# A change to a kernel

A Trainium2 kernel in raw Bass. Each change is traced through the code before it is run; then its result is given, and at the end why.

## The inputs

From the reference program:

~~~python
D_MODEL = 1024
BATCH = 1
SEQ = 512
DEPTH = 2
CTX_LEN = 256
GRID_W = 64
N_BRANCH = 4
BRANCH_W = D_MODEL // N_BRANCH
MLA_HEADS = 4
MLA_NOPE = 64
MLA_ROPE = 32
MLA_V = 64
MLA_Q_LORA = 256
MLA_KV_LORA = 128
ML_HEADS = 4
ML_DH = 64
ML_CONV = 3
ML_CHUNK = 64
GLA_HEADS = 4
GLA_DK = 32
GLA_DV = 64
GLA_RANK = 16
GLA_TAU = 16.0
GLA_CHUNK = 64
DIFF_HEADS = 4
DIFF_DQK = 32
DIFF_DV = 64
ROPE_DIM = 32
ROPE_BASE = 10000.0
Q_BLOCK = 128
N_EXPERTS = 16
EC_CAPACITY = 2
EXPERT_FF = 1408
NEG_BIG = -1e30
EPS = 1e-6
MLA_COLS = (MLA_Q_LORA, MLA_KV_LORA, MLA_ROPE)
ML_COLS = (2 * ML_HEADS * ML_DH, ML_HEADS * ML_DH, ML_HEADS * ML_DH, 2 * ML_HEADS, 2 * ML_HEADS)
GLA_COLS = (GLA_HEADS * GLA_DK, GLA_HEADS * GLA_DK, GLA_HEADS * GLA_DV, GLA_HEADS * GLA_DV, 2 * GLA_RANK)
DIFF_COLS = (DIFF_HEADS * 2 * DIFF_DQK, DIFF_HEADS * 2 * DIFF_DQK, DIFF_HEADS * DIFF_DV)
MIXER_COLS = (sum(MLA_COLS), sum(ML_COLS), sum(GLA_COLS), sum(DIFF_COLS))
N_IN = sum(MIXER_COLS)
~~~

The reference program's inputs, by name, type and shape:

~~~text
x: float32 [1, 512, 1024]
c: float32 [1, 1024]
ctx: float32 [1, 256, 1024]
c_ctx: float32 [1024]
w_ada: float32 [2, 1024, 6144]
b_ada: float32 [2, 6144]
g_mix_pre: float32 [2, 1024]
g_mix_post: float32 [2, 1024]
g_ffn_pre: float32 [2, 1024]
g_ffn_post: float32 [2, 1024]
w_in: float32 [2, 1024, 3024]
g_q_lat: float32 [2, 256]
w_uq: float32 [2, 256, 384]
g_kv_lat: float32 [2, 128]
w_ukv: float32 [2, 128, 512]
w_conv: float32 [2, 3, 512]
b_conv: float32 [2, 512]
b_igate: float32 [2, 2, 4]
b_fgate: float32 [2, 2, 4]
g_mlstm_out: float32 [2, 256]
w_alpha2: float32 [2, 2, 16, 128]
b_alpha: float32 [2, 2, 128]
g_gla_out: float32 [2, 256]
diff_lambda: float32 [2, 4, 32]
g_diff_out: float32 [2, 256]
w_branch: float32 [2, 4, 256, 1024]
w_gate: float32 [2, 1024, 4096]
b_gate: float32 [2, 4096]
w_out: float32 [2, 1024, 1024]
w_router: float32 [2, 1024, 16]
w_e_gate: float32 [2, 16, 1024, 1408]
w_e_up: float32 [2, 16, 1024, 1408]
w_e_down: float32 [2, 16, 1408, 1024]
~~~

## The kernel

This version passes the check below. Parts that the changes do not touch are left out, as marked.

~~~python
import math
from contextlib import ExitStack
import numpy as np
import concourse.bass as bass
from concourse import mybir
F32 = mybir.dt.float32
ALU = mybir.AluOpType
AF = mybir.ActivationFunctionType
AX = mybir.AxisListType
P = 128
D = 1024
KD = D // P
CTX, LAT = 256, 512
T = CTX + LAT
NT = T // P
CT = CTX // P
DEPTH = 2
NE = 16
FF = 1408
NF = FF // P
CAP_L, CAP_C = 2 * LAT // NE, 2 * CTX // NE
CAPS = CAP_L + CAP_C
EPS = 1e-6
NEG_BIG = -1e30
SLOTS = 3
# ... lines 26 to 31 stand in the diff
    ada = [f"ada{q}" for q in range(ADA_FIRST, ADA_ALL)] if L == 0 else []
    return (["mla0"] + ada + ["ml0", "ml1", "mg00", "mg01", "gl0", "gl1", "mg10", "mg11", "df0", "df1"]
            + ["mg20", "mg21", "mg30", "mg31", "wo0", "wo1"])
PIECE = {(0, f"ada{_q}"): _q for _q in range(ADA_FIRST)}
N_IN, N_EXP = [ADA_FIRST], []
for _L in range(DEPTH):
# ... lines 38 to 44 stand in the diff
         ("g_diff", 2), ("w_router", 128), ("lam", 128), ("b_i", 1), ("b_f", 1),
         ("w_alpha", 256), ("w_uq", 768), ("w_ukv", 512)]
PK = {}
# ... lines 48 to 51 left out
PACK_W = _at
# ... lines 53 to 63 left out
def constants():
    c = np.zeros((P, CONST_W), np.float32)
    def put(name, a):
# ... lines 67 to 71 left out
    same = (s // 64) == (t // 64)
# ... lines 73 to 89 left out
        self.eng, self.sems, self.own = eng, sems, own
        self.n, self.k, self.per, self.e = {}, {}, {}, None
# ... lines 92 to 100 left out
    def nth(self, name, by=1):
        return self.value(name, by)
    def begin(self, e, per):
        self.e, self.per, self.k = e, per, {}
# ... lines 105 to 108 left out
def hybrid_layers(nc, I, out, stop=None):
    ctx = ExitStack()
    with ctx:
        def sb(name, cols):
            return ctx.enter_context(nc.sbuf_tensor(name, [P, cols], F32))
        X = sb("X", NT * D)[:, :].rearrange("p (t d) -> p t d", t=NT)
        HT = sb("HT", KD * T)[:, :].rearrange("p (k t) -> p k t", k=KD)
        YTr = sb("YT", 8 * T)[:, :]
        ring = sb("ring", SLOTS * SLOT)
        const = sb("const", CONST_W)
        packs = sb("pack", PACK_W)
        small = sb("small", 660 + KD * 32 + 96)
# ... lines 121 to 127 left out
        idx = ctx.enter_context(nc.sbuf_tensor("idx", [P, 2], mybir.dt.uint32))
# ... lines 129 to 133 left out
        psum = ctx.enter_context(nc.psum_tensor("psum", [P, 4096], F32))
        banks = [psum[:, i * 512:(i + 1) * 512] for i in range(8)]
# ... lines 136 to 138 left out
        def pk(name):
            s, w = PK[name]
            return packs[:, s:s + w]
# ... lines 142 to 154 stand in the diff
                l, p = divmod(int(name[3:]), PIECES_ADA)
                return 512, I["w_ada"][l, p]
            if name[:2] == "mg":
                c0 = int(name[2]) * D + int(name[3]) * 512
                return 512, I["w_gate"][L, :, c0:c0 + 512]
            if name[:2] == "wo":
                c0 = int(name[2]) * 512
                return 512, I["w_out"][L, :, c0:c0 + 512]
            i = ("mla0", "ml0", "ml1", "gl0", "gl1", "df0", "df1").index(name)
            c0 = sum(W_IN_SPLIT[:i])
            return W_IN_SPLIT[i], I["w_in"][L, :, c0:c0 + W_IN_SPLIT[i]]
        EXP_W = (512, 512, 512, 512, 384, 384)
        EXP_DOWN = (4, 4, 3)
        def slot(n, w=512, k=KD):
            s = (n % SLOTS) * SLOT
# ... lines 170 to 175 stand in the diff
            return 16 * (n // SLOTS + 1)
        marks = {}
        rings = {"a": [(0, (0, 1, 2, 6, 7))], "d": [(0, (3, 4, 5))], "g": [(0, (6, 7))], "t": [(0, (6, 7))]}
        def ring_bank(kind, n):
            start, of = [r for r in rings[kind] if r[0] <= n][-1]
            return banks[of[(n - start) % len(of)]]
        def score_bank(maps, i):
            if maps == 2:
                return psum[:, 0:2048].rearrange("p (m t) -> p m t", m=2)
            at = (0, 6)[i % 2]
            return psum[:, at * 512:at * 512 + T].unsqueeze(1)
        def segs(L, queries=False):
# ... lines 188 to 215 left out
        def area(start, cols):
            assert start + cols <= WORK_W, (start, cols)
            return work[:, start:start + cols]
        def views(spec):
            at, d = 0, {}
# ... lines 221 to 291 left out
        e_ys = area(7 * D, 1024)
        e_xs = area(14 * D, KD * CAPS).rearrange("p (k j) -> p k j", k=KD)
        e_hidT = area(14 * D + KD * CAPS, NF * CAPS).rearrange("p (f j) -> p f j", f=NF)
        xr = X.rearrange("p t d -> p (t d)")
        e_affT, e_wk, e_mk, e_cu = (xr[:, i * T:(i + 1) * T] for i in range(4))
        e_sel = xr[:, 0:NT * CAPS].rearrange("p (t j) -> p t j", t=NT)
        e_ta = xr[:, NT * CAPS:NT * (CAPS + 2)].rearrange("p (t c) -> p t c", t=NT)
# ... lines 299 to 304 stand in the diff
        n_xn = xr[:, 4096:6144].rearrange("p (j n) -> p j n", j=2)
        turns = list(range(CT, NT)) + list(range(CT))
        s_cs = small[:, 0:16].rearrange("p (k j) -> p k j", k=KD)
        s_sc = small[:, 660:660 + KD * 32].rearrange("p (k j) -> p k j", k=KD)
# ... lines 309 to 324 left out
        s_soft = small[:, 412:424].rearrange("p (i t) -> p i t", i=2)
        s_lat = small[:, 412:424].rearrange("p (i t) -> p i t", i=2)
        s_top = small[:, 424:488].rearrange("p (i c) -> p i c", i=8)
        s_cnt = small[:, 488:492]
# ... lines 329 to 335 stand in the diff
            return [(P, 0, n - 256)] + ([(64, n - 256, 256)] if n < 512 else [])
        block = ctx.enter_context(nc.Block())
# ... lines 338 to 340 left out
        def _(pe):
            c = Order(pe, sems, None)
            st = {"a": 0, "d": 0, "g": 0, "s": 0, "t": 0, "unit": 0}
            def job(kind):
                n = st[kind]
                start, of = rings[kind][-1]
                if n - start >= len(of):
                    pe.wait_ge(sems[kind + "_free"], n - len(of) + 1)
                st[kind] = n + 1
                return ring_bank(kind, n)
            def ring(kind, of):
# ... lines 352 to 358 left out
            def stir(kind, n):
                start, of = rings[kind][-1]
# ... lines 361 to 398 left out
            def ada_rows(q):
# ... lines 400 to 403 left out
                for k in range(KD):
                    at = 32 * (k % 4)
# ... lines 406 to 472 left out
                    pe.wait_ge(sems["pack_in"], PACK_ALL[0])
# ... lines 474 to 537 left out
                def turn(i, it):
                    pe.wait_ge(sems["att_p"], c.nth("att_p"))
                    if maps == 2:
                        pe.wait_ge(sems["att_a"], c.nth("att_a"))
                    keys = range(sum(n for _, n in key_pieces(it[1])) // P)
                    for first in range(0, len(keys), 4):
                        transpose_tiles("d", lambda t: p(it, i % 2)[:, t * P:(t + 1) * P], keys[first:first + 4])
                    marks[("T", L, maps, it)] = st["d"]
# ... lines 546 to 787 left out
            def moe(L):
                pe.wait_ge(sems["aff"], c.nth("aff"))
# ... lines 790 to 802 left out
                pe.wait_ge(sems["d_free"], st["d"])
                pe.wait_ge(sems["t_free"], st["t"])
# ... lines 805 to 824 stand in the diff
                    def wpiece(i):
                        n = n0 + i
                        pe.wait_ge(sems[f"w_in{n % SLOTS}"], (e * 3 + (n // SLOTS + 1)) * 16)
                    def gate_up(g):
                        for u in range(2):
# ... lines 830 to 908 stand in the diff
            for L in range(DEPTH):
                SEG, QS, QT = segs(L), segs(L, True), qtiles(L)
                if L:
                    pe.wait_ge(sems["pack_in"], PACK_ALL[L])
# ... lines 913 to 938 left out
        def _(act):
            c = Order(act, sems, "act_order")
            st = {"unit": 0}
            def do(*a, **kw):
                c.seq(act.activation(*a, **kw))
            def copy(dst, src):
                c.seq(act.activation(dst, src, AF.Copy))
# ... lines 946 to 1036 left out
                    act.wait_ge(sems["pack_in"], PACK_ALL[0])
# ... lines 1038 to 1218 left out
            def merge(L):
# ... lines 1220 to 1223 left out
                for x, t in enumerate(QT):
# ... lines 1225 to 1234 left out
                    act.wait_ge(sems["x_new"], c.nth("x_new"))
# ... lines 1236 to 1239 left out
            def rows(row):
# ... lines 1241 to 1247 left out
            def moe(L):
                act.wait_ge(sems["rt_max"], c.nth("rt_max"))
                do(e_aff[:, QT[0]:NT, :], e_aff[:, QT[0]:NT, :], AF.Exp)
                act.sem_inc(sems["rt_exp"], 1)
                cap = CAPS if len(QS) == 2 else CAP_L
# ... lines 1253 to 1262 stand in the diff
                def turned(g):
                    act.wait_ge(sems["hid_t"], c.nth("hid_t"))
# ... lines 1265 to 1285 stand in the diff
                    c.e = None
                c.finish_loop(NE)
                rows(e_row)
                n, more = len(QT), L + 1 < DEPTH
                order = turns if more else QT
                for x in range(n + 2 * more):
                    if x < n:
                        t = order[x]
                        act.wait_ge(sems[f"f_back{t}"], c.nth(f"f_back{t}", 16))
# ... lines 1295 to 1297 left out
                    if more and 1 <= x <= n:
                        act.wait_ge(sems["x_new"], c.nth("x_new"))
# ... lines 1300 to 1309 left out
            act.wait_ge(sems["const_in"], 16)
            act.wait_ge(sems["x_in"], 48)
            for L in range(DEPTH):
                SEG, QS, QT = segs(L), segs(L, True), qtiles(L)
                if L:
                    act.wait_ge(sems["pack_in"], PACK_ALL[L])
# ... lines 1316 to 1328 left out
                    act.wait_ge(sems["amod"], 1)
# ... lines 1330 to 1337 left out
        def _(dve):
            c = Order(dve, sems, "dve_order")
# ... lines 1340 to 1343 left out
            def tt(o_, a, b, op):
                S(dve.tensor_tensor(o_, a, b, op))
            def ts(o_, a, s1, op0, s2=None, op1=None):
                if op1 is None:
                    S(dve.tensor_scalar(o_, a, s1, None, op0))
                else:
                    S(dve.tensor_scalar(o_, a, s1, s2, op0, op1))
            def copy(o_, a):
                S(dve.tensor_copy(o_, a))
# ... lines 1353 to 1393 left out
                dve.sem_inc(sems["x_new"], 1)
# ... lines 1395 to 1752 left out
            def route(L):
# ... lines 1754 to 1766 left out
                dve.sem_inc(sems["aff"], 1)
# ... lines 1768 to 1772 left out
                for off, n in QS:
# ... lines 1774 to 1785 left out
                    one = ones[0:NE, 0:1].to_broadcast([NE, n])
# ... lines 1787 to 1796 left out
            def moe(L):
                route(L)
                t0, nq = QT[0], len(QT)
# ... lines 1800 to 1806 stand in the diff
                    for off, n in QS:
                        a, b = off // P, (off + n) // P
                        w0, cp = (0, CAP_L) if off else (CAP_L, CAP_C)
                        tt(e_sel[:, a:b, w0:w0 + cp], cc("iota")[:, 0:cp].unsqueeze(1).to_broadcast([P, b - a, cp]),
                           s_pc[:, 0, a:b].unsqueeze(2).to_broadcast([P, b - a, cp]), ALU.is_equal)
# ... lines 1812 to 1823 stand in the diff
                    for off, n in QS:
# ... lines 1825 to 1831 stand in the diff
                    dve.sem_inc(sems["xs"], 1)
                def hidden(g):
# ... lines 1834 to 1870 stand in the diff
                    c.e = None
                c.finish_loop(NE - 1)
                expert(NE - 1, True)
                diagonals(1, e_diag)
                n, more = len(QT), L + 1 < DEPTH
                if more:
                    dve.wait_ge(sems["pack_in"], PACK_ALL[L + 1])
# ... lines 1878 to 1880 left out
                dve.wait_ge(sems["grow"], c.nth("grow", len(QS)))
# ... lines 1882 to 1893 left out
            dve.wait_ge(sems["const_in"], 16)
            S(dve.memset(s_sc, 0.0))
            dve.sem_inc(sems["sc_zero"], 1)
            dve.wait_ge(sems["x_in"], 48)
            S(dve.memset(s_hs, 1.0))
            S(dve.memset(s_ms, 1.0))
            for L in range(DEPTH):
                SEG, QS, QT = segs(L), segs(L, True), qtiles(L)
                if L == 0:
                    dve.wait_ge(sems["pack_in"], 16)
# ... lines 1904 to 1907 left out
                    dve.sem_inc(sems["amod"], 1)
# ... lines 1909 to 1915 left out
                    dve.wait_ge(sems["const_in"], 32)
                    dve.wait_ge(sems["pack_in"], PACK_ALL[0])
# ... lines 1918 to 1924 left out
        def _(pool):
            c = Order(pool, sems, "pool_order")
            def moe(L):
# ... lines 1928 to 1938 left out
                    pool.wait_ge(sems["idx_next"], c.nth("idx_next"))
                    pool.nop(nofuse=True)
                    pool.indirect_dma_start(e_rows[0:cap, :], None, xn_rows[L][:, :],
                                            bass.IndirectOffsetOnAxis(idx[0:cap, 0:1], 0)).then_inc(sems["rows_in"], 16)
                def scatter():
                    pool.wait_ge(sems["idx_now"], c.nth("idx_now"))
                    pool.wait_ge(sems["ys_a"], c.nth("ys_a"))
                    pool.wait_ge(sems["ys_d"], c.nth("ys_d"))
                    pool.nop(nofuse=True)
                    pool.indirect_dma_start(f_rows[L][:, :], bass.IndirectOffsetOnAxis(idx[0:cap, 1:2], 0), e_ys[0:cap, :], None,
                                            compute_op=ALU.add).then_inc(sems["scat"], 16)
                    pool.wait_ge(sems["scat"], c.nth("scat", 16))
                    pool.sem_inc(sems["put"], 1)
                if L == 0:
                    pool.sem_inc(sems["put"], 1)
# ... lines 1954 to 1957 left out
                per = {"idx_next": 1, "rows_t": 1, "idx_now": 1, "ys_a": 1, "ys_d": 1, "scat": 16}
                with pool.Fori(0, NE - 1) as e:
                    c.begin(e, per)
                    pool.wait_ge(sems["rows_t"], c.nth("rows_t"))
# ... lines 1962 to 1971 left out
                        pool.wait_ge(sems["x_new"], NT + i + 1)
# ... lines 1973 to 1996 left out
        def need(eng, n):
            if n in piece_done:
# ... lines 1999 to 2008 stand in the diff
            sp.dma_start(const[:, 0:CONST_FIRST], I["const"][:, 0:CONST_FIRST]).then_inc(sems["const_in"], 16)
            sp.dma_start(packs[:, 0:PACK_FIRST], I["pack"][0][:, 0:PACK_FIRST]).then_inc(sems["pack_in"], 16)
            sp.dma_start(X[:, CT:NT, :], I["x"][0].rearrange("(t p) d -> p t d", p=P)).then_inc(sems["x_in"], 16)
            sp.dma_start(X[:, 0:CT, :], I["ctx"][0].rearrange("(t p) d -> p t d", p=P)).then_inc(sems["x_in"], 16)
# ... lines 2013 to 2019 stand in the diff
                else:
                    sp.dma_start(slot(n, w), src.rearrange("(k p) n -> p k n", p=P)).then_inc(w_in[n % SLOTS], 16)
            def stream_branch(L, n_, half):
                m = 2 * n_ + half
# ... lines 2024 to 2030 left out
            for L in range(DEPTH):
                for name in layer_pieces(L):
                    stream(L, name)
                    if name == "mla0" and L == 0:
                        sp.dma_start(packs[:, PACK_FIRST:], I["pack"][0][:, PACK_FIRST:]).then_inc(sems["pack_in"], 16)
                        sp.dma_start(const[:, CONST_FIRST:], I["const"][:, CONST_FIRST:]).then_inc(sems["const_in"], 16)
                    if name[:2] == "mg":
                        stream_branch(L, int(name[2]), int(name[3]))
                    if name == "wo0":
                        sp.wait_ge(sems["branch_done"], 4 * (L + 1))
                        if L == 0:
                            sp.dma_start(o_x[:, CT:NT, :], I["x"][0].rearrange("(t p) d -> p t d", p=P)).then_inc(sems["x_back"], 16)
                            sp.dma_start(o_x[:, 0:CT, :], I["ctx"][0].rearrange("(t p) d -> p t d", p=P)).then_inc(sems["x_back"], 16)
                        else:
                            sp.wait_ge(sems["x_saved"], 16 * (LAT // P))
                            sp.dma_start(o_x[:, CT:NT, :], x_rows.rearrange("(t p) d -> p t d", p=P)).then_inc(sems["x_back"], 16)
                n0 = N_EXP[L]
                def piece(e, i):
                    if i < 6:
                        s = (i // 2) * 512
                        src = I[("w_e_gate", "w_e_up")[i % 2]][L, e, s * D:(s + EXP_W[i]) * D].rearrange("(p x) -> p x", p=P)
                        sp.dma_start(run(n0 + i, KD * EXP_W[i]), src).then_inc(sems[f"w_in{(n0 + i) % SLOTS}"], 16)
                    else:
                        r = (i - 6) * 512
                        kk = EXP_DOWN[i - 6]
                        src = I["w_e_down"][L, e, r * D:(r + kk * P) * D].rearrange("(p x) -> p x", p=P)
                        sp.dma_start(run(n0 + i, kk * D), src).then_inc(sems[f"w_in{(n0 + i) % SLOTS}"], 16)
                def freed(e, i):
                    i -= SLOTS
# ... lines 2060 to 2081 stand in the diff
                sp.dma_start(out[0, i * P:(i + 1) * P, :], o_x[:, t, :]).then_inc(sems["out_done"], 16)
            sp.wait_ge(sems["out_done"], 16 * (LAT // P))
def key_pieces(t):
    return [(0, CTX)] if t < CT else [(0, 512), (512, T - 512)]
def ml_tiles(L, d, j):
    first = CT if L == DEPTH - 1 else 0
    if d == 0:
        ts = range(j, NT)
    elif j < CT:
        ts = list(range(0, j + 1)) + list(range(CT, NT))
    else:
        ts = range(CT, j + 1)
    return [t for t in ts if t >= first]
def ml_runs(L, d, j):
    runs = []
# ... lines 2097 to 2113 left out
def pack_layer(I, L):
    p = np.zeros((P, PACK_W), np.float32)
    def put(name, a):
# ... lines 2117 to 2139 left out
    L = w.shape[0]
# ... lines 2141 to 2152 left out
def column_pieces(w):
    L, E, d, f = w.shape
    rows = w.reshape(L, E, d // P, P, f)
    return np.concatenate([rows[..., s:s + 512].transpose(0, 1, 3, 2, 4).reshape(L, E, -1) for s in range(0, f, 512)], -1)
def row_pieces(w):
# ... lines 2158 to 2163 stand in the diff
    I = {k: np.ascontiguousarray(v) for k, v in inputs.items()}
    cs = np.stack([_cols(I["c"][0], 8), _cols(I["c_ctx"], 8)], -1).reshape(P, 16)
    arrays = {
        "x": I["x"], "ctx": I["ctx"], "cs": np.ascontiguousarray(cs), "const": constants(),
        "pack": np.stack([pack_layer(I, L) for L in range(DEPTH)]), "w_in": order_w_in(I["w_in"]),
    }
    for n in ("w_branch", "w_gate", "w_out"):
        arrays[n] = I[n]
# ... lines 2172 to 2179 stand in the diff
    hybrid_layers(nc, aps, out)
    r = run(nc, [{f"in_{n}": a for n, a in arrays.items()}], core_ids=[0])
    return r.results[0]["out_x"]
~~~

## The check

Each version is built for the chip and then run in the instruction-level simulator with its race detector on. The run must end, and the outputs must be finite and agree with the reference within bounds. A version can fail by a data race, a semaphore race, a deadlock, NaN or inf, wrong values, a read of memory that it has not written, or a refusal by the build. The simulator fills memory that was never written with NaN and refuses most reads of bytes that still belong to an earlier tile. The race detector takes semaphore waits and drains, with what follows from them, as order. Queue order serves between TensorE's matmuls and transposes, except in the row-tile case below; on another engine it does not order a compute instruction's write after an earlier compute instruction's read, whatever the distance. It also counts as data races, when nothing orders them, two engines on one PSUM bank and 32-partition quadrant, reads included; two matmuls from different row tiles of one tiling mode into one bank and quadrant; and two Pool instructions in which different Q7 cores both read or both write the same 16 partitions, the cores being counted from each operand's start partition. A wait on an engine's compute instruction covers its earlier compute instructions. Most reads of SBUF or PSUM bytes last written under another tensor's name are refused, padding included.

## Change 1, to the kernel above

~~~diff
--- before.py
+++ after.py
@@ -26,6 +26,15 @@
 SLOT = KD * 512
 PIECES_ADA = 12
 PIECES_EXP = 9
+SUBS = 4
+SUB = SLOTS * SLOT // SUBS
+PIECES_K = 12
+GU = (8, 6)
+YS = (4, 3)
+FF_HALF = FF // 2
+DOWN_K = ((3, 9, 4), (10, 0, 6), (1, 7, 2), (8, 5))
+LAT_AT = {3: 0, 9: 64, 4: 128, 10: 192, 0: 256, 6: 320, 1: 384, 7: 448, 2: 512, 8: 576, 5: 640}
+CTX_AT = {3: 704, 0: 736, 9: 768, 6: 800, 4: 832, 1: 864, 10: 896, 7: 928, 5: 960, 2: 992, 8: 1056}
 ADA_FIRST = 4
 ADA_ALL = DEPTH * PIECES_ADA
 def layer_pieces(L):
@@ -38,7 +47,7 @@
     for _i, _name in enumerate(layer_pieces(_L)):
         PIECE[_L, _name] = N_IN[_L] + _i
     N_EXP.append(N_IN[_L] + len(layer_pieces(_L)))
-    N_IN.append(N_EXP[_L] + PIECES_EXP * NE)
+    N_IN.append(N_EXP[_L])
 W_IN_SPLIT = (456, 512, 512, 304, 512, 512, 256)
 _PACK = [("g_mix_pre", 8), ("g_ffn_pre", 8), ("g_mix_post", 8), ("g_ffn_post", 8), ("b_ada", 48), ("b_gate", 32),
          ("g_q", 2), ("g_kv", 1), ("w_conv", 12), ("b_conv", 4), ("b_alpha", 2), ("g_ml", 2), ("g_gla", 2),
@@ -142,13 +151,13 @@
         ident, ones = cc("ident"), cc("ones")
         names = ["dve_order", "act_order", "pool_order", "a_done", "a_free", "d_done", "d_free", "x_free", "row_free", "pv_done",
                  "g_done", "g_free", "s_done", "s_free", "t_done", "t_free", "wbr0", "wbr1", "x_saved", "x_back", "ml_stored", "ml_bc0", "ml_bc1", "ml_bc2", "ml_bc3",
-                 "const_in", "pack_in", "x_in", "w_in0", "w_in1", "w_in2", "out_done", "x_new", "amod",
+                 "const_in", "pack_in", "x_in", "w_in0", "w_in1", "w_in2", "we_in0", "we_in1", "we_in2", "we_in3", "out_done", "x_new", "amod",
                  "silc", "sc_zero", "mod", "mrow", "ssq", "ms", "rt", "xn", "mla_q", "mla_c", "mla_kr", "mla_r", "mla_n", "mla_tm", "mla_kv", "mla_rope",
                  "att_max", "att_p", "att_a", "hs_ms", "hs_rt", "branch_done", "y_ready", "ml_raw", "ml_conv", "ml_qk", "ml_x",
                  "ml_l", "ml_m", "ml_e", "ml_rows", "ml_w", "ml_mask", "ml_s", "gl_in", "gl_x", "gl_l", "gl_g", "gl_e",
                  "gl_ops", "gl_att", "gl_state", "lam_p", "lam_e", "gate", "mg_sum", "yo", "diag", "grow",
                  "rt_max", "rt_exp", "aff", "pos", "sel", "chosen", "idx_next", "idx_now", "xn_stored", "zeros", "zeroed",
-                 "rows_in", "rows_t", "xs", "gu", "silu", "hid", "hid_t", "hid_f", "ys", "ys_a", "ys_d", "scat", "put"] + [f"f_back{t}" for t in range(NT)]
+                 "rows_in", "rows_t", "xs", "gu", "up", "silu", "hid", "hid_t", "hid_f", "ys", "ys_a", "ys_d", "scat", "put"] + [f"f_back{t}" for t in range(NT)]
         sems = {n: ctx.enter_context(nc.semaphore(n)) for n in names}
         def source(L, name):
             if name[:3] == "ada":
@@ -170,6 +179,9 @@
             return ring[:, s:s + k * w].rearrange("p (k n) -> p k n", k=k)
         def run(n, cols):
             s = (n % SLOTS) * SLOT
+            return ring[:, s:s + cols]
+        def sub(i, cols):
+            s = ((i + 2) % SUBS) * SUB
             return ring[:, s:s + cols]
         w_in = [sems[f"w_in{i}"] for i in range(SLOTS)]
         def landings(n):
@@ -299,6 +311,10 @@
         e_rows = xr[:, NT * (CAPS + 2):NT * (CAPS + 2) + D]
         e_hid = xr[:, 4 * T:4 * T + FF]
         e_sg = xr[:, 4 * T + FF:4 * T + FF + 1024].rearrange("p (b n) -> p b n", b=2)
+        k_hid = xr[:, 4 * T:4 * T + 2 * FF_HALF - 320]
+        k_sg = xr[:, 4 * T + 1088:4 * T + 2176]
+        k_hidT = area(14 * D + KD * CAPS, 1088)
+        k_cut = ((0, 0, 352), (1, 352, 704), (2, 704, 1088))
         e_row = xr[:, 0:2048].rearrange("p (j n) -> p j n", j=2)
         e_diag = xr[:, 2048:4096].rearrange("p (j k c) -> p j k c", j=2, k=KD)
         facc = YTr.rearrange("p (t d) -> p t d", t=NT)
@@ -329,7 +345,7 @@
         s_pc = small[:, 492:504].rearrange("p (i t) -> p i t", i=2)
         s_mrow = area(WORK_W - 1024, 1024).rearrange("p (b n) -> p b n", b=2)
         s_l = small[:, 512:640]
-        s_sel = small[:, 504:506]
+        s_sel = small[:, 504:508].rearrange("p (i g) -> p i g", i=2)
         def parts(n, cap):
             if cap != 64:
                 return [(cap, 0, n)]
@@ -805,20 +821,24 @@
                 cap = CAPS if len(QS) == 2 else CAP_L
                 two = cap == 64
                 n0 = N_EXP[L]
+                picked = banks[5][:, 0:4] if two else banks[7][:, 256:260]
+                turned = 2 if two else 3
                 def choose():
                     pe.wait_ge(sems["sel"], c.nth("sel"))
-                    for t in QT:
-                        ins = pe.matmul(banks[5][0:cap, 0:2], e_sel[:, t, 0:cap], e_ta[:, t, :], start=(t == QT[0]), stop=(t == QT[-1]))
-                    if two:
-                        for t in QT:
-                            ins = pe.matmul(banks[5][64:64 + cap, 0:2], e_sel[:, t, 0:cap], e_ta[:, t, :],
-                                            start=(t == QT[0]), stop=(t == QT[-1]))
+                    for t in range(CT, NT):
+                        for lo in (0, 64):
+                            ins = pe.matmul(picked[lo:lo + CAP_L, 0:2], e_sel[:, t, 0:CAP_L], e_ta[:, t, :],
+                                            start=(t == CT), stop=(t == NT - 1))
+                    for t in range(0 if two else CT):
+                        for q in range(4):
+                            ins = pe.matmul(picked[32 * q:32 * q + CAP_C, 2:4], e_sel[:, t, CAP_L:CAPS], e_ta[:, t, :],
+                                            start=(t == 0), stop=(t == CT - 1))
                     ins.then_inc(sems["chosen"], 1)
                 def turn_rows():
                     pe.wait_ge(sems["rows_in"], c.nth("rows_in", 16))
                     pe.nop(nofuse=True)
                     for k in range(KD):
-                        ins = pe.transpose(banks[2 + k // 4][:, (k % 4) * cap:(k % 4 + 1) * cap], e_rows[0:cap, k * P:(k + 1) * P],
+                        ins = pe.transpose(banks[turned + k // 4][:, (k % 4) * cap:(k % 4 + 1) * cap], e_rows[0:cap, k * P:(k + 1) * P],
                                            ident[0:cap, 0:cap])
                     ins.then_inc(sems["rows_t"], 1)
                 def expert(e, last):
@@ -830,79 +850,142 @@
                             wpiece(2 * g + u)
                             n = EXP_W[2 * g + u]
                             w = slot(n0 + 2 * g + u, n)
-                            for k in range(KD if two else 0):
+                            for k in range(KD):
                                 b = banks[(0, 2, 0)[g] + u]
                                 pe.matmul(b[0:64, 0:256], e_xs[:, k, 0:64], w[:, k, 0:256], start=(k == 0), stop=(k == KD - 1))
                                 ins = pe.matmul(b[64:128, 0:n - 256], e_xs[:, k, 0:64], w[:, k, 256:n],
                                                 start=(k == 0), stop=(k == KD - 1))
-                            for f in range(0 if two else n // P):
-                                b = banks[(0, 2, 0)[g] + u]
-                                for k in range(KD):
-                                    for half in range(2):
-                                        lo, c0 = 64 * half, f * P + 64 * half
-                                        ins = pe.matmul(b[lo:lo + 64, f * cap:(f + 1) * cap], w[:, k, c0:c0 + 64], e_xs[:, k, 0:cap],
-                                                        start=(k == 0), stop=(k == KD - 1))
                             ins.then_inc(sems["gu"], 1)
                     def turn_hidden(g):
                         pe.wait_ge(sems["hid"], c.nth("hid"))
                         pe.nop(nofuse=True)
                         b = banks[(4, 5, 4)[g]]
-                        for j in range(2 if two else 0):
+                        for j in range(2):
                             rows = P if 4 * g + 2 + j < NF else 64
                             ins = pe.transpose(b[:, j * P:j * P + rows], e_hid[0:rows, 512 * g + j * P:512 * g + (j + 1) * P],
                                                ident[0:rows, 0:rows])
                         ins.then_inc(sems["hid_t"], 1)
                     def down(i):
-                        if two or i == 2:
-                            pe.wait_ge(sems["hid_f"], c.nth("hid_f"))
+                        pe.wait_ge(sems["hid_f"], c.nth("hid_f"))
                         wpiece(6 + i)
                         kk = EXP_DOWN[i]
                         w = slot(n0 + 6 + i, 1024, kk)
                         for k in range(kk):
                             f = 4 * i + k
-                            at = 4 * i + ((0, 2, 1, 3)[k] if two else k)
+                            at = 4 * i + (0, 2, 1, 3)[k]
                             for half in range(2):
-                                lo = 64 * half if two else 0
-                                ins = pe.matmul(banks[6 + half][lo:lo + cap, :], e_hidT[:, at, 0:cap], w[:, k, half * 512:half * 512 + 512],
-                                                start=(f == 0), stop=(f == NF - 1))
+                                lo = 64 * half
+                                ins = pe.matmul(banks[6 + half][lo:lo + CAP_L, :], e_hidT[:, at, 0:CAP_L],
+                                                w[:, k, half * 512:half * 512 + 512], start=(f == 0), stop=(f == NF - 1))
                         ins.then_inc(sems["ys"], 1)
                     pe.wait_ge(sems["xs"], c.nth("xs"))
                     gate_up(0)
                     if not last:
                         choose()
                     gate_up(1)
-                    if two:
-                        turn_hidden(0)
-                    else:
-                        pe.wait_ge(sems["hid_f"], c.nth("hid_f"))
+                    turn_hidden(0)
                     gate_up(2)
                     if not last:
                         pe.wait_ge(sems["idx_next"], c.nth("idx_next"))
-                    if two:
-                        turn_hidden(1)
-                    else:
-                        pe.wait_ge(sems["hid_f"], c.nth("hid_f"))
+                    turn_hidden(1)
                     if not last:
                         turn_rows()
                     pe.wait_ge(sems["ys_a"], c.nth("ys_a"))
                     pe.wait_ge(sems["ys_d"], c.nth("ys_d"))
                     down(0)
-                    if two:
-                        turn_hidden(2)
+                    turn_hidden(2)
                     down(1)
                     down(2)
+                def expert_both(e, last):
+                    def wpiece(i):
+                        pe.wait_ge(sems[f"we_in{(i + 2) % SUBS}"], (e * 3 + (i // SUBS + 1)) * 16)
+                    def product(i, b):
+                        wpiece(i)
+                        w = sub(i, 2 * FF).rearrange("p (k n) -> p k n", k=2)
+                        for j in range(2):
+                            k = 2 * (i % 4) + j
+                            on = {"start": k == 0, "stop": k == KD - 1}
+                            for x, c0, c1 in k_cut[0:2]:
+                                for half in range(2):
+                                    lo = 64 * half
+                                    ins = pe.matmul(banks[b + x][lo:lo + CAP_L, 0:352], e_xs[:, k, 0:CAP_L],
+                                                    w[:, j, half * FF_HALF + c0:half * FF_HALF + c1], **on)
+                                if k == KD - 1 and b:
+                                    ins.then_inc(sems["up"], 1)
+                            for q in range(4):
+                                s = (q // 2) * FF_HALF + (q % 2) * 320
+                                ins = pe.matmul(banks[b + 2][32 * q:32 * q + CAP_C, 0:384], e_xs[:, k, CAP_L:CAPS],
+                                                w[:, j, s:s + 384], **on)
+                        ins.then_inc(sems["gu"], 1)
+                    def turn_hidden():
+                        def turn(b, at, hid, lo, hi, r0=0, r1=P):
+                            return pe.transpose(banks[b][0:hi - lo, at:at + r1 - r0], hid[r0:r1, lo:hi], ident[r0:r1, r0:r1])
+                        def turn_high(b, at, hid, lo, r0, r1):
+                            return pe.matmul(banks[b][64:128, at:at + r1 - r0], hid[r0:r1, lo:lo + 64], ident[r0:r1, r0:r1],
+                                             start=True, stop=True)
+                        lat, ctx_ = k_hid[:, 0:FF_HALF], k_hid[:, FF_HALF:FF_HALF + 384]
+                        pe.wait_ge(sems["hid"], c.nth("hid"))
+                        pe.nop(nofuse=True)
+                        turn(0, 0, lat, 0, 128)
+                        turn(0, 128, lat, 128, 256)
+                        pe.wait_ge(sems["hid"], c.nth("hid"))
+                        pe.nop(nofuse=True)
+                        turn(0, 256, lat, 320, 448)
+                        turn(0, 384, lat, 448, 576).then_inc(sems["hid_t"], 1)
+                        turn(1, 0, lat, 576, 704)
+                        turn(1, 128, lat, 256, 320, 0, 64)
+                        turn_high(1, 128, lat, 256, 64, P)
+                        pe.wait_ge(sems["hid"], c.nth("hid"))
+                        pe.nop(nofuse=True)
+                        turn(1, 192, ctx_, 0, 128)
+                        turn(1, 320, ctx_, 128, 256).then_inc(sems["hid_t"], 1)
+                        turn(2, 0, ctx_, 256, 384)
+                        turn_high(2, 0, ctx_, 256, 64, 96).then_inc(sems["hid_t"], 1)
+                    def down(i):
+                        wpiece(2 * KD // 2 + i)
+                        w = sub(2 * KD // 2 + i, len(DOWN_K[i]) * D).rearrange("p (k n) -> p k n", n=D)
+                        for j, f in enumerate(DOWN_K[i]):
+                            on = {"start": (i, j) == (0, 0), "stop": f == DOWN_K[-1][-1]}
+                            for half in range(2):
+                                lo = 64 * half
+                                pe.matmul(banks[6][lo:lo + CAP_L, :], k_hidT[:, LAT_AT[f]:LAT_AT[f] + CAP_L],
+                                          w[:, j, half * 512:half * 512 + 512], **on)
+                        for j, f in enumerate(DOWN_K[i]):
+                            on = {"start": (i, j) == (0, 0), "stop": f == DOWN_K[-1][-1]}
+                            for q in range(4):
+                                ins = pe.matmul(banks[7][32 * q:32 * q + CAP_C, 0:256], k_hidT[:, CTX_AT[f]:CTX_AT[f] + CAP_C],
+                                                w[:, j, q * 256:q * 256 + 256], **on)
+                        ins.then_inc(sems["ys"], 1)
+                    pe.wait_ge(sems["xs"], c.nth("xs"))
+                    product(0, 0)
+                    pe.wait_ge(sems["ys_a"], c.nth("ys_a"))
+                    pe.wait_ge(sems["ys_d"], c.nth("ys_d"))
+                    if not last:
+                        choose()
+                    for i in range(1, 4):
+                        product(i, 0)
+                    for i in range(4, 8):
+                        product(i, 3)
+                    turn_hidden()
+                    if not last:
+                        pe.wait_ge(sems["idx_next"], c.nth("idx_next"))
+                        turn_rows()
+                    pe.wait_ge(sems["hid_f"], c.nth("hid_f", 3))
+                    for i in range(4):
+                        down(i)
                 choose()
                 stir_bank(banks[0], 14)
                 turn_rows()
                 stir_bank(banks[0], 5)
                 pe.wait_ge(sems["idx_next"], c.nth("idx_next"))
-                per = {"xs": 1, "sel": 1, "idx_next": 1, "rows_in": 16, "ys_a": 1, "ys_d": 1, "hid_f": 3} | ({"hid": 3} if two else {})
+                per = {"xs": 1, "sel": 1, "idx_next": 1, "rows_in": 16, "ys_a": 1, "ys_d": 1, "hid_f": 3, "hid": 3}
+                one = expert if two else expert_both
                 with pe.Fori(0, NE - 1) as e:
                     c.begin(e, per)
-                    expert(e, False)
+                    one(e, False)
                     c.e = None
                 c.finish_loop(NE - 1)
-                expert(NE - 1, True)
+                one(NE - 1, True)
                 pe.wait_ge(sems["ys_a"], c.nth("ys_a"))
                 pe.wait_ge(sems["ys_d"], c.nth("ys_d"))
             pe.wait_ge(sems["const_in"], 16)
@@ -1253,10 +1336,7 @@
                 def hidden(g):
                     act.wait_ge(sems["gu"], c.nth("gu"))
                     n = EXP_W[2 * g]
-                    if cap != 64:
-                        m = (n // P) * cap
-                        do(e_sg[:, g % 2, 0:m], banks[(0, 2, 0)[g]][:, 0:m], AF.Silu)
-                    for rows, c0, c1 in parts(n, cap) if cap == 64 else ():
+                    for rows, c0, c1 in parts(n, cap):
                         do(e_sg[0:rows, g % 2, c0:c1], banks[(0, 2, 0)[g]][0:rows, c0:c1], AF.Silu)
                     act.sem_inc(sems["silu"], 1)
                     c.nth("gu")
@@ -1265,21 +1345,35 @@
                     n = min(4, NF - 4 * g)
                     copy(e_hidT[:, 4 * g:4 * g + n, 0:cap], banks[(4, 5, 4)[g]][:, 0:n * cap].rearrange("p (f j) -> p f j", f=n))
                     act.sem_inc(sems["hid_f"], 1)
+                def hidden_both():
+                    act.wait_ge(sems["gu"], c.nth("gu", 4))
+                    for x, c0, c1 in k_cut:
+                        do(k_sg[:, c0:c1], banks[x][:, 0:c1 - c0], AF.Silu)
+                        act.sem_inc(sems["silu"], 1)
+                    c.nth("gu", 4)
+                    for x, c0, c1 in ((0, 0, 512), (1, 512, 960), (2, 960, 1088)):
+                        act.wait_ge(sems["hid_t"], c.nth("hid_t"))
+                        copy(k_hidT[:, c0:c1], banks[x][:, 0:c1 - c0])
+                        act.sem_inc(sems["hid_f"], 1)
                 def expert():
-                    hidden(0)
-                    hidden(1)
                     if cap == 64:
+                        hidden(0)
+                        hidden(1)
                         turned(0)
-                    hidden(2)
-                    if cap == 64:
+                        hidden(2)
                         turned(1)
                         turned(2)
+                    else:
+                        hidden_both()
                     act.wait_ge(sems["idx_now"], c.nth("idx_now"))
-                    act.wait_ge(sems["ys"], c.nth("ys", 3))
-                    do(e_ys[0:cap, 0:512], banks[6][0:cap, :], AF.Copy, scale=s_sel[0:cap, 1:2])
+                    act.wait_ge(sems["ys"], c.nth("ys", YS[L]))
+                    do(e_ys[0:CAP_L, 0:512], banks[6][0:CAP_L, :], AF.Copy, scale=s_sel[0:CAP_L, 1, 0:1])
+                    for q in range(2 if cap != 64 else 0):
+                        do(e_ys[CAP_L:CAPS, 256 * q:256 * q + 256], banks[7][32 * q:32 * q + CAP_C, 0:256], AF.Copy,
+                           scale=s_sel[32 * q:32 * q + CAP_C, 1, 1:2])
                     act.sem_inc(sems["ys_a"], 1)
                 act.sem_inc(sems["ys_a"], 1)
-                per = {"gu": 6, "idx_now": 1, "ys": 3, "act_order": 4 + 4 * (cap == 64)} | ({"hid_t": 3} if cap == 64 else {})
+                per = {"gu": GU[L], "idx_now": 1, "ys": YS[L], "act_order": 8 if cap == 64 else 9, "hid_t": 3}
                 with act.Fori(0, NE) as e:
                     c.begin(e, per)
                     expert()
@@ -1800,7 +1894,8 @@
                 S(dve.memset(e_sel, 0.0))
                 ts(e_ta[:, :, 0], cc("tokens"), -float(first_row[L]), ALU.add)
                 cap = CAPS if len(QS) == 2 else CAP_L
-                both = P if cap == 64 else cap
+                picked = banks[5][:, 0:4] if cap == 64 else banks[7][:, 256:260]
+                turned = 2 if cap == 64 else 3
                 def select(e):
                     copy(s_pc[:, 0, t0:NT], e_pos[:, t0:NT, bass.ds(e, 1)].squeeze(2))
                     copy(e_ta[:, t0:NT, 1], e_aff[:, t0:NT, bass.ds(e, 1)].squeeze(2))
@@ -1812,12 +1907,16 @@
                     dve.sem_inc(sems["sel"], 1)
                 def next_chosen():
                     dve.wait_ge(sems["chosen"], c.nth("chosen"))
-                    copy(idx[0:cap, 0:1], banks[5][0:cap, 0:1])
-                    copy(s_sel[0:both, 0:1], banks[5][0:both, 1:2])
+                    copy(idx[0:CAP_L, 0:1], picked[0:CAP_L, 0:1])
+                    if cap != 64:
+                        copy(idx[CAP_L:CAPS, 0:1], picked[CAP_L:CAPS, 2:3])
+                        copy(s_sel[:, 0, :], picked.rearrange("p (g c) -> p g c", g=2)[:, :, 1])
+                    else:
+                        copy(s_sel[:, 0, 0:1], picked[:, 1:2])
                     dve.sem_inc(sems["idx_next"], 1)
                 def now_chosen():
                     copy(idx[0:cap, 1:2], idx[0:cap, 0:1])
-                    copy(s_sel[0:both, 1:2], s_sel[0:both, 0:1])
+                    copy(s_sel[:, 1, 0:1 + (cap != 64)], s_sel[:, 0, 0:1 + (cap != 64)])
                     dve.sem_inc(sems["idx_now"], 1)
                 def tokens():
                     dve.wait_ge(sems["rows_t"], c.nth("rows_t"))
@@ -1825,7 +1924,7 @@
                         j, at, cp = (0, 0, CAP_L) if off else (1, CAP_L, CAP_C)
                         for q in range(2):
                             tt(e_xs[:, 4 * q:4 * q + 4, at:at + cp],
-                               banks[2 + q][:, 0:4 * cap].rearrange("p (k j) -> p k j", k=4)[:, :, at:at + cp],
+                               banks[turned + q][:, 0:4 * cap].rearrange("p (k j) -> p k j", k=4)[:, :, at:at + cp],
                                s_A[:, 1, j, 4 * q:4 * q + 4].unsqueeze(2).to_broadcast([P, 4, cp]), ALU.mult)
                         x = e_xs[:, :, at:at + cp]
                         tt(x, x, s_B[:, 1, j, :].unsqueeze(2).to_broadcast([P, KD, cp]), ALU.add)
@@ -1834,37 +1933,47 @@
                     dve.wait_ge(sems["silu"], c.nth("silu"))
                     dve.wait_ge(sems["gu"], c.nth("gu", 2))
                     n = EXP_W[2 * g]
-                    if cap != 64:
-                        f = n // P
-                        tt(e_hidT[:, 4 * g:4 * g + f, 0:cap], e_sg[:, g % 2, 0:f * cap].rearrange("p (f j) -> p f j", f=f),
-                           banks[(0, 2, 0)[g] + 1][:, 0:f * cap].rearrange("p (f j) -> p f j", f=f), ALU.mult)
-                        dve.sem_inc(sems["hid_f"], 1)
-                    for rows, c0, c1 in parts(n, cap) if cap == 64 else ():
+                    for rows, c0, c1 in parts(n, cap):
                         tt(e_hid[0:rows, 512 * g + c0:512 * g + c1], e_sg[0:rows, g % 2, c0:c1],
                            banks[(0, 2, 0)[g] + 1][0:rows, c0:c1], ALU.mult)
-                    if cap == 64:
+                    dve.sem_inc(sems["hid"], 1)
+                def hidden_both():
+                    for x, c0, c1 in k_cut:
+                        dve.wait_ge(sems["silu"], c.nth("silu"))
+                        if x < 2:
+                            dve.wait_ge(sems["up"], c.nth("up"))
+                        else:
+                            dve.wait_ge(sems["gu"], c.nth("gu", 8))
+                        tt(k_hid[:, c0:c1], k_sg[:, c0:c1], banks[3 + x][:, 0:c1 - c0], ALU.mult)
                         dve.sem_inc(sems["hid"], 1)
                 def expert(e, last):
                     if not last:
                         select(e + 1)
-                    hidden(0)
+                    if cap == 64:
+                        hidden(0)
                     dve.wait_ge(sems["put"], c.nth("put"))
                     now_chosen()
                     if not last:
                         next_chosen()
-                    hidden(1)
-                    hidden(2)
+                    if cap == 64:
+                        hidden(1)
+                        hidden(2)
+                    else:
+                        hidden_both()
                     if not last:
                         tokens()
-                    dve.wait_ge(sems["ys"], c.nth("ys", 3))
-                    ts(e_ys[0:cap, 512:1024], banks[7][both - cap:both, :], s_sel[both - cap:both, 1:2], ALU.mult)
+                    dve.wait_ge(sems["ys"], c.nth("ys", YS[L]))
+                    ts(e_ys[0:CAP_L, 512:1024], banks[7 if cap == 64 else 6][64:64 + CAP_L, :], s_sel[64:64 + CAP_L, 1, 0:1], ALU.mult)
+                    for q in range(2, 4 if cap != 64 else 2):
+                        ts(e_ys[CAP_L:CAPS, 256 * q:256 * q + 256], banks[7][32 * q:32 * q + CAP_C, 0:256],
+                           s_sel[32 * q:32 * q + CAP_C, 1, 1:2], ALU.mult)
                     dve.sem_inc(sems["ys_d"], 1)
                 select(0)
                 next_chosen()
                 tokens()
                 dve.sem_inc(sems["ys_d"], 1)
-                per = {"silu": 3, "gu": 6, "chosen": 1, "rows_t": 1, "ys": 3, "put": 1,
-                       "dve_order": 2 + len(QS) + 2 + 3 + (cap == 64) + 3 * len(QS) + 1 + 2}
+                per = {"silu": 3, "gu": GU[L], "chosen": 1, "rows_t": 1, "ys": YS[L], "put": 1, **({} if cap == 64 else {"up": 2}),
+                       "dve_order": 2 + len(QS) + 2 + 3 + (cap == 64) + 3 * len(QS) + 1 + 2 + 3 * (cap != 64)}
                 with dve.Fori(0, NE - 1) as e:
                     c.begin(e, per)
                     expert(e, False)
@@ -1999,10 +2108,7 @@
                 name, v = piece_done[n]
                 eng.wait_ge(sems[name], v)
             else:
-                L = max(L for L in range(DEPTH) if N_EXP[L] <= n)
-                i = n - (N_IN[L + 1] - SLOTS)
-                assert 0 <= i < SLOTS
-                eng.wait_ge(sems["ys"], (L + 1) * NE * 3 - (SLOTS - 1 - i))
+                raise KeyError(n)
         @block.sync
         def _(sp):
             sp.dma_start(s_cs, I["cs"].rearrange("p (k j) -> p k j", k=KD)).then_inc(sems["x_in"], 16)
@@ -2013,7 +2119,9 @@
             def stream(L, name):
                 n = PIECE[L, name]
                 w, src = source(L, name)
-                if n >= SLOTS:
+                if L and n < N_IN[L] + SLOTS:
+                    sp.wait_ge(sems["ys"], YS[0] * NE - (2 if n == N_IN[L] else 0))
+                elif n >= SLOTS:
                     need(sp, n - SLOTS)
                 if name[:3] == "ada":
                     sp.dma_start(run(n, KD * w), src).then_inc(w_in[n % SLOTS], 16)
@@ -2060,22 +2168,51 @@
                     if i < 0:
                         i, e = i + PIECES_EXP, e - 1
                     if i < 6:
-                        sp.wait_ge(sems["gu"], e * 6 + (L * NE * 6 + i + 1))
+                        sp.wait_ge(sems["gu"], e * 6 + (L * NE * GU[0] + i + 1))
                     else:
-                        sp.wait_ge(sems["ys"], e * 3 + (L * NE * 3 + i - 6 + 1))
-                for i in range(PIECES_EXP):
-                    if i < SLOTS:
+                        sp.wait_ge(sems["ys"], e * 3 + (L * NE * YS[0] + i - 6 + 1))
+                def piece_both(e, i):
+                    if i < 8:
+                        cols, s = 2 * FF, (i % 4) * 2 * FF * P
+                        src = I[("w_e_gate", "w_e_up")[i // 4]]
+                    else:
+                        cols, s = len(DOWN_K[i - 8]) * D, 3 * (i - 8) * D * P
+                        src = I["w_e_down"]
+                    sp.dma_start(sub(i, cols), src[L, e, s:s + cols * P].rearrange("(p x) -> p x", p=P)
+                                 ).then_inc(sems[f"we_in{(i + 2) % SUBS}"], 16)
+                def freed_both(e, i):
+                    i -= SUBS
+                    if i < 0:
+                        sp.wait_ge(sems["ys"], (e - 1) * 4 + (i + 5))
+                    elif i < 8:
+                        sp.wait_ge(sems["gu"], e * 8 + (i + 1))
+                    else:
+                        sp.wait_ge(sems["ys"], e * 4 + (i - 8 + 1))
+                if L == 0:
+                    for i in range(SLOTS):
                         need(sp, n0 + i - SLOTS)
-                    else:
-                        freed(0, i)
-                    piece(0, i)
-                    if i == SLOTS - 1 and L + 1 < DEPTH:
-                        sp.wait_ge(sems["aff"], L + 1)
-                        sp.dma_start(packs[:, :], I["pack"][L + 1]).then_inc(sems["pack_in"], 16)
-                with sp.Fori(1, NE) as e:
+                    for i in range(PIECES_K):
+                        if i >= SUBS:
+                            freed_both(0, i)
+                        piece_both(0, i)
+                        if i == SUBS - 1:
+                            sp.wait_ge(sems["aff"], L + 1)
+                            sp.dma_start(packs[:, :], I["pack"][L + 1]).then_inc(sems["pack_in"], 16)
+                    with sp.Fori(1, NE) as e:
+                        for i in range(PIECES_K):
+                            freed_both(e, i)
+                            piece_both(e, i)
+                else:
                     for i in range(PIECES_EXP):
-                        freed(e, i)
-                        piece(e, i)
+                        if i < SLOTS:
+                            need(sp, n0 + i - SLOTS)
+                        else:
+                            freed(0, i)
+                        piece(0, i)
+                    with sp.Fori(1, NE) as e:
+                        for i in range(PIECES_EXP):
+                            freed(e, i)
+                            piece(e, i)
             last = sum(2 * len(qtiles(L)) for L in range(DEPTH)) - LAT // P
             for i, t in enumerate(range(CT, NT)):
                 sp.wait_ge(sems["x_new"], last + i + 1)
@@ -2158,6 +2295,15 @@
     L, E, f, d = w.shape
     return np.concatenate([w[:, :, r:r + 512].reshape(L, E, -1, P, d).transpose(0, 1, 3, 2, 4).reshape(L, E, -1)
                            for r in range(0, f, 512)], -1)
+def row_pairs(w):
+    E, d, f = w.shape
+    at = lambda a, b: list(range(a * P, b * P))
+    cols = (at(3, 5) + at(5, 6)[:64] + at(0, 3) + at(9, 11) + at(5, 6)[64:] + at(6, 9))
+    return w[:, :, cols].reshape(E, d // (2 * P), 2, P, f).transpose(0, 1, 3, 2, 4).reshape(E, -1)
+def row_triples(w):
+    E, f, d = w.shape
+    rows = w.reshape(E, NF, P, d)
+    return np.concatenate([rows[:, list(of)].transpose(0, 2, 1, 3).reshape(E, -1) for of in DOWN_K], -1)
 def kernel(**inputs):
     import concourse.bacc as bacc
     from concourse.bass_utils import run_bass_kernel_spmd as run
@@ -2172,8 +2318,8 @@
     arrays["w_ada"] = np.ascontiguousarray(
         I["w_ada"].reshape(DEPTH, KD, P, PIECES_ADA, 512).transpose(0, 3, 2, 1, 4).reshape(DEPTH, PIECES_ADA, P, KD * 512))
     for n in ("w_e_gate", "w_e_up"):
-        arrays[n] = column_pieces(I[n])
-    arrays["w_e_down"] = row_pieces(I["w_e_down"])
+        arrays[n] = np.concatenate([row_pairs(I[n][0])[None], column_pieces(I[n][1:])])
+    arrays["w_e_down"] = np.concatenate([row_triples(I["w_e_down"][0])[None], row_pieces(I["w_e_down"][1:])])
     nc = bacc.Bacc("TRN2", target_bir_lowering=False, num_devices=1)
     aps = {n: nc.dram_tensor(f"in_{n}", a.shape, F32, kind="ExternalInput").ap() for n, a in arrays.items()}
     out = nc.dram_tensor("out_x", (1, LAT, D), F32, kind="ExternalOutput").ap()
~~~

### Trace

1. Hunks in order.
- Constants: SUBS=4, SUB=3072, GU, YS, DOWN_K, LAT_AT, CTX_AT.
- `N_IN` drops the expert pieces. Semaphores we_in0..3 and up are added.
- `sub`, `k_hid`, `k_sg`, `k_hidT` and `k_cut` are added. `s_sel` grows to small 504:508.
- PE: `choose` writes `picked` (bank 7 cols 256:260 in layer 0, bank 5 in layer 1). `turn_rows` goes to banks 3,4 in layer 0. `expert_both` is added.
- ACT: `hidden_both`, new e_ys copies and new `per`. DVE: the same kinds of change.
- SP: `need`, `stream`, `piece_both`, `freed_both`.
- Host: `row_pairs`, `row_triples`.

2. Ring numbering. `N_IN[0]`=4 and layer 0 has 1+20+10+6=37 pieces, so `N_EXP[0]`=41=`N_IN[1]`. Does w_in still count right? Layer 0 experts no longer increment w_in, and n skips no numbers, so `16*(n//SLOTS+1)` matches. Layer 1 experts wait `(e*3+(n//SLOTS+1))*16` with nine pieces over three slots, which is also right.

3. Is the ring free for the first sub pieces? Sub 0 occupies 6144:9216, sub 1 9216:12288, sub 2 0:3072, sub 3 3072:6144. SP runs `need` for all of the last three layer pieces before any of them, so every 4096-column slot is drained. The largest piece is 3*1024=3072, exactly SUB; gate pieces are 2816.

4. Reuse within experts. Piece 4 takes sub 0's place and waits gu >= 8e+1. Piece 11 waits gu >= 8e+8. Next expert's piece 0 waits ys >= (e-1)*4+1, which is the previous down(0), piece 8, in the same sub. Piece 3 waits for down(3), piece 11. we_in gains 3 landings per expert, and PE waits `(e*3+(i//SUBS+1))*16`: 16, 32, 48, then 64.

5. Entry to layer 1. n=41 is slot 2, 8192:12288, which overlaps the last down(0) at 6144:9216 and down(1) at 9216:12288. The wait is 64-2=62, after both. n=42 (0:4096) and n=43 (4096:8192) wait 64. Later `need(n-3)` falls on stream pieces. `freed` in layer 1 is offset by 16*8=128 gu and 16*4=64 ys, matching what PE produced.

6. Host layout. `cols` is blocks 3,4, low half of 5, blocks 0,1,2 (704), then 9,10, high half of 5, 6,7,8 (704). `row_pairs` gives [4,P,2,1408], agreeing with offset `(i%4)*2*FF*P` and the k=2 view. `row_triples` gives P×3×D at `3*(i-8)*D*P`, with the last piece of two rows. Flat sizes match layer 1's, so the concatenation is legal.

7. `product`. Banks b and b+1 get 352 columns each on partitions 0:64 and 64:128. Bank b+2 gets 384 columns from s=0, 320, 704, 1024 on the four quadrants; 1024+384=1408 stays inside. Can one start clear another group's bits? The interleaved groups lie in different quadrants, and the Trainium skill's PSUM page clears bits per bank × quadrant, so no.

8. `turn_hidden`. lat 0:128 gives blocks 3|9 at 0|64, lat 128:256 gives 4|10, 320:448 gives 0|6, 448:576 gives 1|7, 576:704 gives 2|8 at 512|576. Block 5 low is at bank 1 col 128 partitions 0:64, and block 5 high on 64:128, hence 640. ctx 0:128 gives 3,0,9,6 at 704..800; ctx 128:256 gives 4,1,10,7 at 832..928. ctx 256:384 gives 5,2,(5),8 at 960, 992, -, 1056; `turn_high` overwrites 64:128 of cols 0:32 with block 5 high from rows 64:96. All agree with the tables.

9. Do row tiles conflict there? In bank 1 the 64-row transpose writes quadrants 0,1 and `turn_high` quadrants 2,3: no shared quadrant. In bank 2 the overwritten transpose is a full 128-row operation, a different tiling mode from rows 64:96, so it is not two row tiles of one mode.

10. Gate bank turnover. The first `hid` follows silu(0), so bank 0 is read out and k_hid 0:352 is written; lat 0:256 is used. The second covers bank 1 and 352:704, the third bank 2. ACT's copies take bank 0 after hid_t 1, bank 1 (448 cols) after 2, bank 2 (128) after 3; PE has left each by then. The next product(0,0) touches banks 0..2 only after `hid_f` 3.

11. Up banks. `up` fires for x=0 and x=1 in product(7), on the high-half matmul, which covers earlier ones; DVE reads bank 3 while PE writes 4,5. Bank 5 waits gu 8. `turn_rows` writes banks 3,4 after three `hid` waits. Their reads end before `xs`, which precedes the next product.

12. `choose` in bank 7. It runs after ys_a and ys_d, so the previous results are read out. The context group's start at cols 2:4 clears bits after the latent group is complete; the data stay. DVE reads `picked` before idx_next, and PE waits idx_next before down. The last expert skips both. The first choose waits `sel`, behind routing; the drains in lines 790 to 804 are partly hidden.

13. Results. ACT reads quadrants 0,1 of banks 6 and 7, DVE quadrants 2,3, so they never meet in one. e_ys columns 0:512 and 512:1024 are separate. Starts 0,32,64,96 are quadrant starts; the scale pointer shares its data's partitions. DVE has no two SBUF tensor inputs here. idx 64:96 comes from picked 64:96 col 2, written by q=2. s_sel slot 1 is rewritten only after `put`, after the ys_a and ys_d reads.

14. Counts. ACT layer 0: 3+3+1+2=9; layer 1: 4+3+1=8. DVE layer 0: select 4, now 2, next 3, hidden 3, tokens 6, results 3 = 21, and the formula gives 18+3. gu 4+4=8, up 2, hid 3, hid_t 3, hid_f 3, ys 4 all balance.

15. Storage. k_hid 3072:4160 and k_sg 4160:5248 miss e_rows 588:1612. k_hid crosses 64 columns of n_xn, as k_sg does; e_sg at 4480 already crossed both halves. e_diag overwrites k_hid after the last ys. k_hidT ends at 16192, 32 further than e_hidT; WORK_W is hidden, as are possible names on small 506:508.

16. Deadlock? PE product(0) needs xs; choose needs sel, ys_a, ys_d of the previous expert; DVE reaches `next_chosen` after `put`, which needs only earlier scatters. ACT needs gu 4. No cycle appears. The pack load waits aff after four freely issued pieces.

17. Nothing printed fails. The riskiest access is `picked` sharing bank 7 with down, closed by PE's ys_a/ys_d waits before `choose` and idx_next before down. Hidden widths leave a small refusal or overlap risk. The forecast is a pass.

Verdict before the run: it passes the check (chance of passing: 80 in 100).

### Result

The version passed the check.

## Why change 1 passed

A near version failed with a data race:

~~~text
PsumBankConflict: PSUM bank conflict (core 0): PE WRITE(psum) and the earlier PE WRITE(psum) both use PSUM bank 2, partitions 64-95, and nothing orders them: the earlier instruction is PE instruction #3273 and engine PE is only synchronized with PE instructions through #3262. PSUM collision: two Tensor Engine matmuls from different row tiles (stationary operands at SBUF partitions 32 and 96, tiling mode 32x64) write the same PSUM bank quadrant (partitions 64-127 and 64-127) without ordering. The PE array runs different row tiles of one tiling mode concurrently; on trn2 this is NRT error 1004 (PSUM_COLLISION) at 4 or more fp32 columns per matmul and silently wrong sums at 1-2 columns.
[cut]
~~~

From that version to this one:

~~~diff
--- before.py
+++ after.py
@@ -940,7 +940,5 @@
                         turn(1, 192, ctx_, 0, 128)
                         turn(1, 320, ctx_, 128, 256).then_inc(sems["hid_t"], 1)
-                        turn(2, 0, ctx_, 256, 320)
-                        turn_high(2, 32, ctx_, 320, 32, 64)
-                        turn_high(2, 96, ctx_, 320, 96, P)
+                        turn(2, 0, ctx_, 256, 384)
                         turn_high(2, 0, ctx_, 256, 64, 96).then_inc(sems["hid_t"], 1)
                     def down(i):
@@ -2123,5 +2121,5 @@
                 w, src = source(L, name)
                 if L and n < N_IN[L] + SLOTS:
-                    sp.wait_ge(sems["ys"], YS[0] * NE - (SLOTS - 1) + n - N_IN[L])
+                    sp.wait_ge(sems["ys"], YS[0] * NE - (2 if n == N_IN[L] else 0))
                 elif n >= SLOTS:
                     need(sp, n - SLOTS)
~~~

The fragile place is bank 2 in `turn_hidden`. The near version split the last context transpose. `turn(2, 0, ctx_, 256, 320)` filled only partitions 0:64. Partitions 64:128 were then filled by three `turn_high` matmuls, from rows 32:64, 96:128 and 64:96. Each has a 32-row stationary operand, and all write bank 2, partitions 64:128. Nothing orders them, which matches the message: operands at "partitions 32 and 96, tiling mode 32x64". The pair is `turn_high(2, 32, ...)` and `turn_high(2, 96, ...)`, the only two of the three whose rows start at partitions 32 and 96.

The deciding rule is stated by the message and by the Trainium skill's PSUM page: two TensorE writes from different row tiles of one tiling mode must not meet in one bank and quadrant. Disjoint columns do not help.

This version uses `turn(2, 0, ctx_, 256, 384)`. One 128-row transpose places block 2 at columns 32:64 and block 8 at 96:128, on all partitions. Only block 5's high half remains, written by the single `turn_high(2, 0, ctx_, 256, 64, 96)` over columns 0:32. No second 32-row tile shares its quadrants. The transpose before it uses all 128 rows, so it is not another row tile of that mode, and the matmuls complete in program order. In bank 1 the 64-row transpose and its `turn_high` use separate quadrants. The chip's behaviour here is not run.

The second hunk of the near diff is a separate matter that the message does not report. The near version waited `ys` 62, 63 and 64 for n = 41, 42 and 43. Piece 42 fills ring columns 0:4096, and the last down(3) reads its weights at 3072:5120, so 63 was one short for it. This version waits 64 there.

The trace in hindsight. The forecast was right. Step 9 decided it: bank 2 receives one 128-row transpose and one 32-row `turn_high`, and bank 1's two 64-row tiles stay in different quadrants. Step 5 rightly checked the other line that differs, the wait of 64 for n=42. Recounted against the printed code: N_EXP[0] 41, ys entry 62 and 64, act_order 9, dve_order 21, k_hid 3072:4160, k_hidT end 16192. Step 17 ranked `picked` in bank 7 as riskiest; the near run shows bank 2 was the tighter place, already closed in step 9. Steps 12, 15 and 17 left open the hidden drains, WORK_W and names on `small`; the result settles these for the build and simulator only.

To carry over. When small transposes or identity matmuls are packed into one PSUM bank, list for each its stationary start partition, its row count and its output quadrants. Two different row tiles of one tiling mode must not write one bank and quadrant unordered, even at disjoint columns.
